# A change to a kernel

A Trainium2 kernel in raw Bass. Each change is traced through the code before it is run; then its result is given, and at the end why.

## The inputs

From the reference program:

~~~python
D_MODEL = 1024
BATCH = 1
SEQ = 256
DEPTH = 2
D_CONV = D_MODEL // 2
D_POOL = D_MODEL // 2
CONV_K = 31
POOL_WINDOWS = (2, 4, 8, 16)
N_POOL_GROUPS = len(POOL_WINDOWS)
POOL_GROUP = D_POOL // N_POOL_GROUPS
POOL_OUT_GROUP = D_MODEL // N_POOL_GROUPS
N_BRANCHES = 2
D_IN = 2 * D_CONV + D_POOL + N_BRANCHES * D_MODEL
N_EXPERT_GROUPS = 4
EXPERTS_PER_GROUP = 8
N_EXPERTS = N_EXPERT_GROUPS * EXPERTS_PER_GROUP
TOP_K = 2
D_EXPERT = D_MODEL // 4
N_MOD = 6
EPS = 1e-6
HEAD_DIM = 64
DIFF_HEADS = 4
DIFF_VDIM = 2 * HEAD_DIM
SB_HEADS = 8
DIFF_WIDTH = DIFF_HEADS * DIFF_VDIM
SB_WIDTH = SB_HEADS * HEAD_DIM
MIX_WIDTH = DIFF_WIDTH + SB_WIDTH
DIFF_QK = DIFF_HEADS * 2 * HEAD_DIM
SB_QK = SB_HEADS * HEAD_DIM
IN_WIDTH = 2 * DIFF_QK + DIFF_WIDTH + 2 * SB_QK + SB_WIDTH
Q_BLOCK = 128
PEER_HEADS = 8
N_KEYS = 128
N_EXPERTS_2 = N_KEYS * N_KEYS
PEER_TOPK = 16
HALF_Q = 128
QUERY_DIM = 2 * HALF_Q
TOKEN_CHUNK = 128
DEEPNORM_ALPHA = (2.0 * DEPTH) ** 0.25
LN_EPS = 1e-5
def setup_inputs(seed=0):
    out = dict(first_inputs(seed))
    for name, value in second_inputs(seed + 1).items():
        if name != "x":
            out[name + "_2"] = value
    return out
def setup_inputs(seed=0):
    import zlib
    import numpy as np
    out = dict(_drawn_inputs(seed))
    spreads = {}
    factors = {'conv_b': 3.312,
     'conv_ln_g': 2.701,
     'conv_ln_b': 4.582,
     'b_conv_out': 3.813,
     'b_router_group': 4.485,
     'b_router_expert': 4.693,
     'subln_g_2': 5.442}
    for name, (base, spread) in spreads.items():
        noise = np.random.default_rng([zlib.crc32(name.encode()), seed]).standard_normal(out[name].shape)
        drawn = base * np.exp(spread * noise) if base else spread * noise
        out[name] = __import__('jax').numpy.asarray(drawn.astype(out[name].dtype))
    for name, factor in factors.items():
        out[name] = (out[name] * factor).astype(out[name].dtype)
    return out
~~~

## The kernel

This version passes the check below. Parts that the changes do not touch are left out, as marked.

~~~python
import math
from contextlib import ExitStack
import concourse.bass as bass
import numpy as np
from concourse import mybir
F32 = mybir.dt.float32
BF16 = mybir.dt.bfloat16
F32R = mybir.dt.float32r
U32 = mybir.dt.uint32
ALU = mybir.AluOpType
ACT = mybir.ActivationFunctionType
AX = mybir.AxisListType
P = 128
D = 1024
T = 256
L = 2
KC = D // P
TH = T // P
CK = 31
DCONV = 512
CC = DCONV // P
NG, EPG = 4, 8
NE = NG * EPG
NR = NG + NE
EPS1, EPS2 = 1e-6, 1e-5
HD = 64
DH, SH = 4, 8
PH, PTOP, NK = 8, 16, 128
HP = PH * 2
NSEL = PH * PTOP
ALPHA = (2.0 * L) ** 0.25
NEG = -1.0e30
SLOTS = 3
TILE = 2048
HALF = TILE // 2
IN_T, POOL_T, CONV_T, OUT_T = 14, 1, 2, 4
J_IN = 0
J_POOL = J_IN + IN_T
J_CONV = J_POOL + POOL_T
J_OUT = J_CONV + CONV_T
J_MOE = J_OUT + OUT_T
TILES1 = J_MOE + 3 * NE
IN2_T, WO_T, WQ_T, KEY_T, U_T = 12, 4, 8, 1, NK // 2
J_WO = IN2_T
J_WQ = J_WO + WO_T
J_KEY = J_WQ + WQ_T
J_U = J_KEY + KEY_T
J_V = J_U + U_T
TILES2 = J_V + U_T
TILES = L * (TILES1 + TILES2)
HALVES1, HALVES2 = 2 * 3 * NE, 2 * 2 * U_T
C_V = 2 * U_T
ADA_G = 4
ADA_GROUPS = L * 6 * D // 256 // ADA_G
ADA_BUFS = 3
assert TILES1 % SLOTS == 0 and TILES2 % SLOTS == 0
HEAD = 10
G4 = T // 4
LB = 3
UN_POOL, UN_CONV, UN_OUT, UN_ROUT = 14, 18, 22, 26
UNITS1 = 27
UN_WO, UN_WQ, UN_SC, UN_U = 12, 16, 24, 32
# ... lines 63 to 66 left out
def columns(parts):
    at, out = 0, {}
    for name, n in parts:
        out[name] = (at, at + n)
        at += n
    return out, at
# ... lines 73 to 77 left out
COLC, NCOLC = columns([("final_g", KC), ("c", KC)])
def program(nc, w_ada, wstream, x_in, params1, params2, consts, inv_count, out):
    ctx = ExitStack()
    with ctx:
        def sb(name, shape, dt=F32):
            return ctx.enter_context(nc.sbuf_tensor(name, shape, dt))
        def sem(name):
            return ctx.enter_context(nc.semaphore(name))
        slot = [sb(f"slot{i}", [P, TILE]) for i in range(SLOTS)]
        w_hi = [sb(f"w_hi{i}", [P, HALF], F32R) for i in range(2)]
        w_lo = [sb(f"w_lo{i}", [P, HALF], F32R) for i in range(2)]
        arena = sb("arena", [P, NK, T])
# ... lines 90 to 103 left out
        eact = sb("eact", [P, 2, 2, T], F32R)
        lamb = sb("lamb", [P, 16])
        rsm = sb("rsm", [P, 16])
        REGION = nc.sbuf_usable_end // 32 * 32 - 4 * 2 * KC * T
        assert nc.sbuf_base <= REGION
        x_parts = nc.alloc_sbuf_tensor_at("x_parts", [P, 2, KC, T], F32R, offset=REGION)
        HOTS = 3
        hot = nc.alloc_sbuf_tensor_at("hot", [P, HOTS, 2, 4, P], F32, offset=REGION)
        gated_hot = nc.alloc_sbuf_tensor_at("gated_hot", [P, 2, 4, P], F32, offset=REGION + 4 * HOTS * 8 * P)
        x_hi, x_lo = x_parts[:, 0], x_parts[:, 1]
        act_hi = [x_parts[:, 0, b, :] for b in range(2)]
        act_lo = [x_parts[:, 1, b, :] for b in range(2)]
        def par(t, cols, name):
            a, b = cols[name]
            return t[:, a:b]
        def area(at, n):
            return arena[:, at:at + n, :]
        def flat(at, n):
            return arena[:, at:at + n, :].rearrange("p a b -> p (a b)")
        ADA_IN = [flat(32 * b, 32).rearrange("p (j k n) -> p j k n", j=ADA_G, k=KC) for b in range(ADA_BUFS)]
        ADA_SUM = [area(105 + ADA_G * b, ADA_G) for b in range(2)]
        SQ, H = area(0, 8), area(8, 8)
        UA, SG = area(16, 4), area(20, 4)
        GA, GB = area(24, 8), area(32, 8)
        YA, YB, MIX = area(40, 8), area(48, 8), area(56, 8)
        VPAD = flat(64, 5)[:, 0:CC * (T + CK - 1)].rearrange("p (c t) -> p c t", c=CC)
        UP, CV = area(69, 4), area(73, 4)
        PPAD = [flat(77 + 5 * i, 5)[:, 0:CC * (T + 16)].rearrange("p (c t) -> p c t", c=CC) for i in range(4)]
        PLD, INVC, TMP1 = area(97, 4), area(101, 4), area(105, 8)
        MEAN, VAR, RSTD = area(113, 1), area(114, 1), area(115, 1)
        CVN, CVS = area(116, 4), area(120, 4)
        RT = flat(73, 4)
        SGM, EACT, GU = area(77, 2), area(79, 2), area(81, 2)
        DIAG = flat(83, 1).rearrange("p (h t) -> p h t", h=TH)
        CMB = flat(84, 1)[:, 0:TH * NE].rearrange("p (h e) -> p h e", h=TH)
        DQ, DK, SQT, SKT = area(0, 4), area(4, 4), area(8, 4), area(12, 4)
        DV = flat(16, 4).rearrange("p (h n) -> p h n", h=TH)
        SV = flat(20, 4).rearrange("p (h n) -> p h n", h=TH)
        ALIBI = area(24, 8).rearrange("p (h b) t -> p h b t", h=DH)
        SCO = [area(32 + 2 * i, 2) for i in range(2)]
        EXO = [area(36 + 2 * i, 2) for i in range(2)]
        ATT = [area(40 + i, 1) for i in range(2)]
        ATT_T = area(42, 8).rearrange("p (h b) t -> p h b t", h=DH)
        DIFF, DSQ, DRS = area(50, 4), area(54, 4), area(58, 4)
        MIXT = area(62, 8)
        SW = 384
        ZS, NA, L1, LF, WW = (flat(70 + 6 * i, 6).rearrange("p (g t) -> p g t", g=4) for i in range(5))
        MASK = flat(100, 2)[:, 0:SW]
        YC, SQ2, TMP2 = area(0, 8), area(8, 8), area(16, 8)
        MEAN2, VAR2, RSTD2 = area(24, 1), area(25, 1), area(26, 1)
        QT = area(28, 16)
        SC = [flat(112 + 8 * h, 8).rearrange("p (s n) -> p s n", s=HP) for h in range(TH)]
        WORK = flat(64, 8).rearrange("p (s n) -> p s n", s=HP)
        CAND, CWORK = area(72, 8), area(80, 8)
        EQ = area(88, 8).rearrange("p (h j) (k a) -> p h j k a", h=PH, k=16)
        EQS = flat(88, 8).rearrange("p (s a) -> p s a", a=16)
        EQH = flat(88, 8).rearrange("p (h j a) -> p h j a", h=PH, j=16)
        TOPV = flat(96, 1).rearrange("p (s j) -> p s j", s=HP)
        TOPI = flat(97, 1).bitcast(U32).rearrange("p (s j) -> p s j", s=HP)
        TOPF = flat(98, 1).rearrange("p (h q j) -> p h q j", h=PH, q=2)
        BV = flat(99, 1)[:, 0:NSEL].rearrange("p (h j) -> p h j", h=PH)
        BP = flat(100, 1)[:, 0:NSEL].bitcast(U32)
        BPH = BP.rearrange("p (h j) -> p h j", h=PH)
        BA = flat(101, 1)[:, 0:NSEL].bitcast(U32)
        BB = flat(102, 1)[:, 0:NSEL].bitcast(U32)
        BF = flat(103, 1).rearrange("p (q s) -> p q s", q=2)
        BE = flat(104, 1).rearrange("p (t h j) -> p t h j", t=TH, h=PH)
        BS = flat(105, 1)[:, 0:TH * PH].rearrange("p (t h) -> p t h", t=TH)
        picks = flat(106, 3).rearrange("p (q t s) -> p q t s", q=3, t=TH)
        acc = ctx.enter_context(nc.psum_tensor("acc", [P, 4, 512], F32))
        lin = [ctx.enter_context(nc.psum_tensor(f"lin{i}", [P, 512], F32)) for i in range(LB)]
        stat = ctx.enter_context(nc.psum_tensor("stat", [P, 512], F32))
        accT = acc[:, :, :].rearrange("p b (c t) -> p (b c) t", c=2)
        G_PS, U_PS, C_PS = lin[0], lin[1], lin[2]
        w_loaded = [sem(f"w_loaded{i}") for i in range(SLOTS)]
        slot_free = [sem(f"slot_free{i}") for i in range(SLOTS)]
        hi_ready = sem("hi_ready")
        split_ready = sem("split_ready")
        half_done = sem("half_done")
# ... lines 183 to 226 left out
        def _(sp):
            sp.dma_start(cst[:, :], consts[:, :]).then_inc(small_loaded, 16)
            with sp.Fori(0, ADA_GROUPS // ADA_BUFS) as i:
                for b in range(ADA_BUFS):
                    sp.wait_ge(ada_free, i * ADA_BUFS + b + 1)
                    for j in range(ADA_G):
                        sp.dma_start(flat(32 * b + KC * j, KC), w_ada[i * (ADA_BUFS * ADA_G) + (b * ADA_G + j)])\
                          .then_inc(ada_loaded[b], 16)
            with sp.Fori(0, TILES // SLOTS) as i:
                for s in range(SLOTS):
                    sp.wait_ge(slot_free[s], i + 1)
                    sp.dma_start(slot[s][:, :], wstream[i * SLOTS + s]).then_inc(w_loaded[s], 16)
        @block.gpsimd
# ... lines 240 to 283 left out
        def _(pe):
            mm = nc.tensor.matmul
            def loaded(count, j):
                pe.wait_ge(w_loaded[j % SLOTS], (count + j // SLOTS + 1) * 16)
                return slot[j % SLOTS]
            def column_sum(value, src, n):
                pe.wait_ge(stat_in, value)
                for k in range(n):
                    last = mm(stat[:, 0:T], ones[:, :], src[:, k, :], start=(k == 0), stop=(k == n - 1))
                last.then_inc(stat_out, 1)
            def linear(count, j, rhs, unit, base_unit):
                w = loaded(count, j)
                pe.wait_ge(lin_free, base_unit + unit + 1)
                bank = lin[unit % LB]
                wv = w[:, :].rearrange("p (k n) -> p k n", k=KC)
                for n in range(2):
                    for k in range(KC):
                        last = mm(bank[:, n * T:(n + 1) * T], wv[:, k, n * P:(n + 1) * P], rhs[:, k, :],
                                  start=(k == 0), stop=(k == KC - 1))
                last.then_inc(slot_free[j % SLOTS], 1)
            for s in range(SLOTS):
                pe.sem_inc(slot_free[s], 1)
            pe.sem_inc(half_done, 2)
            pe.sem_inc(sums_used, 2)
# ... lines 308 to 311 left out
            def open_acc():
                for b in range(4):
                    mm(acc[:, b, :], zeros[:, :], zeros[:, 0:1].to_broadcast([P, 512]), start=True, stop=False)
            def close_acc(done):
                for b in range(4):
                    last = mm(acc[:, b, :], zeros[:, :], zeros[:, 0:1].to_broadcast([P, 512]), start=False, stop=True)
                last.then_inc(done, 1)
            def products(out, hi, lo, x, start, stop):
                n = len(x)
                for i, (cols_, (xh, xl)) in enumerate(x):
                    mm(out, hi[:, cols_], xh, start=(start and i == 0), stop=False)
                    mm(out, hi[:, cols_], xl, start=False, stop=False)
                    last = mm(out, lo[:, cols_], xh, start=False, stop=(stop and i == n - 1))
                return last
            def half_ready(rings, c, j0, parity):
                j = j0 + c // 2
                if c % 2 == 0:
                    pe.wait_ge(split_ready, parity + c // 2 + 1)
                else:
                    pe.wait_ge(slot_free[j % SLOTS], rings + j // SLOTS + 2)
                return w_hi[c % 2], w_lo[c % 2]
# ... lines 333 to 340 left out
            with pe.Fori(0, L) as l:
# ... lines 342 to 349 left out
                for g in range(CC):
                    pe.wait_ge(lin_free, units + UN_POOL + g + 1)
                    bank = lin[(UN_POOL + g) % LB]
                    for n in range(2):
                        last = mm(bank[:, n * T:(n + 1) * T], w[:, (2 * g + n) * P:(2 * g + n + 1) * P],
                                  PLD[:, g, :], start=True, stop=True)
                    last.then_inc(slot_free[J_POOL % SLOTS] if g == CC - 1 else part_done, 1)
                column_sum(l * 4 + 2, CV, CC)
                column_sum(l * 4 + 3, SQ, CC)
                pe.wait_ge(cvs_ready, l + 1)
                for j in range(CONV_T):
                    w = loaded(rings, J_CONV + j)[:, :].rearrange("p (k n) -> p k n", k=CC)
                    for half in range(2):
                        u = UN_CONV + 2 * j + half
                        pe.wait_ge(lin_free, units + u + 1)
                        for n in range(2):
                            for k in range(CC):
                                m = (2 * half + n) * P
                                last = mm(lin[u % LB][:, n * T:(n + 1) * T], w[:, k, m:m + P], CVS[:, k, :],
                                          start=(k == 0), stop=(k == CC - 1))
                        last.then_inc(slot_free[(J_CONV + j) % SLOTS] if half else part_done, 1)
                pe.wait_ge(mixed_ready, l + 1)
                for j in range(OUT_T):
# ... lines 373 to 381 left out
                last.then_inc(part_done, 1)
                pe.wait_ge(lin_free, units + UNITS1 + LB)
                open_acc()
                parity = l * (HALVES1 // 2)
                e0 = l * NE
                pe.wait_ge(h2_split, l + 1)
                def expert_in(c, i, e, bank, free):
                    pe.wait_ge(free, e + 1)
                    for n in range(2):
                        hi, lo = half_ready(rings + i, c + n, J_MOE, parity + i * 3)
                        x = [(slice(k * P, (k + 1) * P), (x_hi[:, k, :], x_lo[:, k, :])) for k in range(KC)]
                        products(bank[:, n * T:(n + 1) * T], hi, lo, x, True, True).then_inc(half_done, 1)
                def spread_weights(e):
                    pe.wait_ge(diag_ready, e + 1)
                    for th in range(TH):
                        last = mm(C_PS[:, th * P:(th + 1) * P], ones[:, :], DIAG[:, th, :], start=True, stop=True)
                    last.then_inc(up_done, 1)
                def expert_down(c, i, e):
                    pe.wait_ge(eact_ready, e + 2)
                    for half in range(2):
                        hi, lo = half_ready(rings + i, c + half, J_MOE, parity + i * 3)
                        for n in range(4):
                            x = [(slice(k * 512 + n * P, k * 512 + (n + 1) * P), (eact[:, 0, k, :], eact[:, 1, k, :]))
                                 for k in range(2)]
                            last = products(accT[:, 4 * half + n, :], hi, lo, x, False, False)
                        last.then_inc(half_done, 1)
# ... lines 408 to 418 left out
            with pe.Fori(0, L) as l:
# ... lines 420 to 423 left out
                for j in range(IN2_T):
                    if j in (4, 5, 10, 11):
# ... lines 426 to 428 left out
                        for th in range(TH):
                            for k in range(KC):
                                last = mm(lin[j % LB][:, th * T:(th + 1) * T], xT[:, k, th * P:(th + 1) * P],
                                          wv[:, k, :], start=(k == 0), stop=(k == KC - 1))
                        last.then_inc(slot_free[j % SLOTS], 1)
                    else:
                        linear(rings, j, xT, j, units)
                def scores(d):
                    b, h = divmod(d, DH)
                    if d >= 2:
                        pe.wait_ge(smax_ready, l * 8 + d - 1)
                    for m in range(2):
                        r = slice(m * HD, (m + 1) * HD)
                        last = mm(acc[:, 2 * (d % 2) + m, 0:(b + 1) * P], DQ[r, h, b * P:(b + 1) * P],
                                  DK[r, h, 0:(b + 1) * P], start=True, stop=True)
                    last.then_inc(sc_done, 1)
                pe.wait_ge(lin_free, units + IN2_T + LB)
                scores(0)
                scores(1)
# ... lines 448 to 502 left out
                for j in range(WQ_T):
                    linear(rings, J_WQ + j, xT, UN_WQ + j, units)
                pe.wait_ge(lin_free, units + UN_SC + LB)
                pe.wait_ge(x3_split, l + 1)
                w = loaded(rings, J_KEY)[:, :].rearrange("p (s n) -> p s n", s=HP)
                for s in range(8):
                    th, q = divmod(s, 4)
                    pe.wait_ge(lin_free, units + UN_SC + s + 1)
                    for a in range(4):
                        hp = 4 * q + a
                        last = mm(lin[(UN_SC + s) % LB][:, a * P:(a + 1) * P], QT[:, hp, th * P:(th + 1) * P],
                                  w[:, hp, :], start=True, stop=True)
                    last.then_inc(slot_free[J_KEY % SLOTS] if s == 7 else part_done, 1)
                parity = l * (HALVES2 // 2) + L * (HALVES1 // 2)
                x = [(slice(k * P, (k + 1) * P), (x_hi[:, k, :], x_lo[:, k, :])) for k in range(KC)]
                def u_tile(j, i):
                    pe.wait_ge(lin_free, units + i * SLOTS + (UN_U + j + 1))
                    for a in range(2):
                        hi, lo = half_ready(rings + i, 2 * j + a, J_U, parity + i * SLOTS)
                        products(lin[(UN_U + j) % LB][:, a * T:(a + 1) * T], hi, lo, x, True, True)\
                            .then_inc(half_done, 1)
# ... lines 524 to 537 left out
                def gate_group(g, i):
                    n = l * G4 + i * 6 + g
                    pe.wait_ge(scaled_hot, n + 1)
                    for t in range(4):
                        last = mm(acc[:, g % HOTS, t * P:(t + 1) * P], gated_hot[:, g % 2, t, :],
                                  hot[:, g % HOTS, 1, t, :], start=True, stop=True)
                    last.then_inc(g_done, 1)
# ... lines 545 to 551 left out
                def v_tile(j, i):
                    for a in range(2):
                        hi, lo = half_ready(rings + i, 2 * j + a, J_V, parity + i * SLOTS + U_T)
                        for n in range(KC):
                            last = products(accT[:, n, :], hi, lo,
                                            [(slice(n * P, (n + 1) * P), (act_hi[a], act_lo[a]))], False, False)
                        last.then_inc(half_done, 1)
# ... lines 559 to 566 left out
        def _(act):
            A = nc.scalar.activation
            def tile_through(rings, j):
                act.wait_ge(slot_free[j % SLOTS], rings + j // SLOTS + 2)
            def high_part(rings, c, j0, number, arena_col=None):
                j = j0 + c // 2
                act.wait_ge(w_loaded[j % SLOTS], (rings + j // SLOTS + 1) * 16)
                act.wait_ge(half_done, number + c + 1)
                if arena_col is not None:
                    A(act_hi[c % 2].unsqueeze(1), arena[:, bass.ds(arena_col, 1), :], ACT.Copy)
                A(w_hi[c % 2][:, :], slot[j % SLOTS][:, (c % 2) * HALF:(c % 2 + 1) * HALF], ACT.Copy)\
                    .then_inc(hi_ready, 1)
            def halves_done(number):
                act.wait_ge(half_done, number + 2)
            def unit1(l, u):
                part = {14: 1, 15: 2, 16: 3, UN_CONV: 4, UN_CONV + 2: 5, UN_ROUT: 6}
                if u in part:
                    act.wait_ge(part_done, l * PARTS1 + part[u])
                elif u < UN_POOL:
                    tile_through(l * (TILES1 // SLOTS), J_IN + u)
                elif u < UN_CONV:
                    tile_through(l * (TILES1 // SLOTS), J_POOL)
                elif u < UN_OUT:
                    tile_through(l * (TILES1 // SLOTS), J_CONV + (u - UN_CONV) // 2)
                else:
                    tile_through(l * (TILES1 // SLOTS), J_OUT + u - UN_OUT)
                return lin[u % LB]
            def unit2(l, u):
                count = l * (TILES2 // SLOTS) + L * TILES1 // SLOTS
                if UN_SC <= u < UN_SC + 7:
                    act.wait_ge(part_done, l * PARTS2 + (L * PARTS1 + u - UN_SC + 1))
                elif u < UN_WO:
                    tile_through(count, u)
                elif u < UN_WQ:
                    tile_through(count, J_WO + u - UN_WO)
                elif u < UN_SC:
                    tile_through(count, J_WQ + u - UN_WQ)
                else:
                    tile_through(count, J_KEY)
                return lin[u % LB]
            def root(value, src, dst):
                act.wait_ge(var_ready, value)
                A(dst, src, ACT.Sqrt).then_inc(std_ready, 1)
# ... lines 610 to 613 left out
            with act.Fori(0, L) as l:
# ... lines 615 to 648 left out
                root(l * 3 + 3, VAR, RSTD)
                A(RT[:, 0:TH * NR], unit1(l, UN_ROUT)[:, 0:TH * NR], ACT.Copy).then_inc(lin_free, 1)
                rings, number = l * (TILES1 // SLOTS), l * HALVES1
                high_part(rings, 0, J_MOE, number)
                high_part(rings, 1, J_MOE, number)
# ... lines 654 to 656 left out
                A(RT[:, 200:216], RT[:, 200:216], ACT.Exp).then_inc(re_ready, 1)
                def expert_silu(e, halves):
                    halves_done(halves)
                    act.wait_ge(eact_ready, l * NE + e + 1)
                    A(SGM, G_PS[:, :].rearrange("p (c t) -> p c t", c=2), ACT.Silu).then_inc(silu_done, 1)
                high_part(rings, 2, J_MOE, number)
                high_part(rings, 3, J_MOE, number)
                expert_silu(0, number + 2)
                high_part(rings, 4, J_MOE, number)
                with act.Fori(0, NE - 1) as i:
                    high_part(rings + i, 5, J_MOE, number + i * 6)
                    high_part(rings + i, 6, J_MOE, number + i * 6)
                    high_part(rings + i, 7, J_MOE, number + i * 6)
                    expert_silu(i + 1, number + i * 6 + 6)
                    high_part(rings + i, 8, J_MOE, number + i * 6)
                    high_part(rings + i, 9, J_MOE, number + i * 6)
                    high_part(rings + i, 10, J_MOE, number + i * 6)
                high_part(rings, HALVES1 - 1, J_MOE, number)
# ... lines 675 to 679 left out
            with act.Fori(0, L) as l:
# ... lines 681 to 683 left out
                for j in range(IN2_T):
# ... lines 685 to 688 left out
                    else:
                        dst = {0: DQ, 1: DK, 3: SQT, 4: SKT}[which][:, 2 * half:2 * half + 2]
                    A(dst, bank, ACT.Copy).then_inc(lin_free, 1)
                def soft(d):
                    b = d // DH
                    act.wait_ge(smax_ready, l * 8 + d + 1)
                    for m in range(2):
                        last = A(EXO[d % 2][:, m, 0:(b + 1) * P], SCO[d % 2][:, m, 0:(b + 1) * P], ACT.Exp,
                                 bias=rsm[:, 4 * (d % 2) + m:4 * (d % 2) + m + 1],
                                 accum_out=rsm[:, 4 * (d % 2) + 2 + m:4 * (d % 2) + 3 + m])
                    last.then_inc(e_ready, 1)
                def move(d):
                    b, h = divmod(d, DH)
                    act.wait_ge(tr_done, l * 8 + d + 1)
                    A(ATT_T[:, h, 0:b + 1, b * P:(b + 1) * P],
                      lin[d % 2][:, 0:(b + 1) * P].rearrange("p (k q) -> p k q", k=b + 1),
                      ACT.Copy).then_inc(tr_out, 1)
                soft(0)
                for d in range(8):
# ... lines 708 to 710 left out
                act.wait_ge(dpv_done, l + 1)
                A(DIFF, accT[:, 0:4, :], ACT.Copy).then_inc(dpv_out, 1)
                act.wait_ge(dvar_ready, l + 1)
                A(DRS, DRS, ACT.Sqrt).then_inc(dstd_ready, 1)
                for w4 in range(2):
# ... lines 716 to 723 left out
                    A(MIXT[:, 4 + 2 * w4:6 + 2 * w4], stat[:, :].rearrange("p (c t) -> p c t", c=2),
                      ACT.Copy).then_inc(spv_out, 1)
                for j in range(WO_T):
                    A(TMP2[:, 2 * j:2 * j + 2], unit2(l, UN_WO + j)[:, :].rearrange("p (c t) -> p c t", c=2),
                      ACT.Copy).then_inc(lin_free, 1)
                root(L * 3 + 1 + l * 2 + 1, VAR2, RSTD2)
                for j in range(WQ_T):
                    A(QT[:, 2 * j:2 * j + 2], unit2(l, UN_WQ + j)[:, :].rearrange("p (c t) -> p c t", c=2),
                      ACT.Copy).then_inc(lin_free, 1)
                for s in range(8):
                    th, q = divmod(s, 4)
                    A(SC[th][:, 4 * q:4 * q + 4, :],
                      unit2(l, UN_SC + s)[:, :].rearrange("p (a n) -> p a n", a=4),
                      ACT.Copy).then_inc(lin_free, 1)
                rings = l * (TILES2 // SLOTS) + L * TILES1 // SLOTS
                number = l * HALVES2 + L * HALVES1
                def gelu(j, i):
                    halves_done(number + i * 6 + (2 * j + 2))
                    A(arena[:, bass.ds(i * 6 + 2 * j, 2), :],
                      lin[(UN_U + j) % LB][:, :].rearrange("p (c t) -> p c t", c=2), ACT.Gelu).then_inc(lin_free, 1)
                def u_steps(i):
                    for s in range(SLOTS):
                        high_part(rings + i, 2 * s + 1, J_U, number + i * 6)
                        high_part(rings + i, 2 * s + 2, J_U, number + i * 6)
                        gelu(s, i)
                high_part(rings, 0, J_U, number)
# ... lines 750 to 756 left out
                A(picksT[:, 0:2, :], acc[:, 2, :].rearrange("p (q t) -> p q t", q=2), ACT.Copy)
                A(picksT[:, 2, :], acc[:, 3, 0:T], ACT.Copy).then_inc(ptr_out, 1)
                with act.Fori(HEAD, U_T // SLOTS) as i:
                    u_steps(i)
                high_part(rings, 2 * U_T - 1, J_U, number)
                gelu(U_T - 1, 0)
                def scale_group(g, i):
                    n = l * G4 + i * 6 + g
                    act.wait_ge(hot_ready, n + 1)
                    act.wait_ge(g_done, n + 1)
                    for t in range(4):
                        last = A(gated_hot[:, g % 2, t, :], hot[:, g % HOTS, 0, t, :], ACT.Identity,
                                 scale=picksT[:, 2, bass.ds(i * 24 + (4 * g + t), 1)])
                    last.then_inc(scaled_hot, 1)
# ... lines 771 to 776 left out
                with act.Fori(0, U_T // SLOTS) as i:
                    for c in range(2 * SLOTS):
                        high_part(rings + i, c, J_V, number + i * 6 + C_V, i * 6 + c)
                for c in range(U_T // SLOTS * 6, 2 * U_T):
                    high_part(rings, c, J_V, number + C_V, c)
                act.wait_ge(v_done, l + 1)
                A(TMP2, accT, ACT.Copy).then_inc(v_out, 1)
                root(L * 3 + 1 + l * 2 + 2, VAR2, RSTD2)
            act.wait_ge(final_ready, 1)
# ... lines 786 to 788 left out
        def _(dve):
            V = nc.vector
            TT, TS, STT = V.tensor_tensor, V.tensor_scalar, V.scalar_tensor_tensor
            def over(ap, n):
                return ap.to_broadcast([P, n, T])
            def rstd(sum_value, root_value, src_bank, n, eps, var, dst):
                dve.wait_ge(stat_out, sum_value)
                TS(var[:, 0, :], src_bank, 1.0 / n, eps, ALU.mult, ALU.add).then_inc(var_ready, 1)
                dve.wait_ge(std_ready, root_value)
                V.reciprocal(dst[:, 0, :], dst[:, 0, :])
                dve.drain()
            def squares(src, dst):
                TT(dst, src, src, ALU.mult).then_inc(stat_in, 1)
            def modulated(dst, gains, shifts):
                TT(dst, xT[:, :, :], over(RSTD, KC), ALU.mult)
                dve.drain()
                for k in range(KC):
                    if shifts is None:
                        TS(xT[:, k, :], dst[:, k, :], gains[:, k:k + 1], None, ALU.mult)
                    else:
                        TS(dst[:, k, :], dst[:, k, :], gains[:, k:k + 1], shifts[:, k:k + 1], ALU.mult, ALU.add)
            def low_part(c, j, number, arena_col=None):
                dve.wait_ge(hi_ready, number + c + 1)
                if arena_col is not None:
                    TT(act_lo[c % 2].unsqueeze(1), arena[:, bass.ds(arena_col, 1), :], act_hi[c % 2].bitcast(F32).unsqueeze(1),
                       ALU.subtract)
                TT(w_lo[c % 2][:, :], slot[j % SLOTS][:, (c % 2) * HALF:(c % 2 + 1) * HALF], w_hi[c % 2][:, :].bitcast(F32),
                   ALU.subtract).then_inc(slot_free[j % SLOTS] if c % 2 else split_ready, 1)
            dve.sem_inc(eact_ready, 1)
            dve.sem_inc(ada_free, ADA_BUFS)
# ... lines 819 to 841 left out
            with dve.Fori(0, L) as l:
                units = l * UNITS1
                def moved(u):
                    dve.wait_ge(lin_free, units + u + 1 + LB)
                squares(xT[:, :, :], SQ)
                rstd(l * 4 + 1, l * 3 + 1, stat[:, 0:T], D, EPS1, VAR, RSTD)
# ... lines 848 to 918 left out
                def r(a, *shape):
                    n = int(np.prod(shape))
                    v = RT[:, a:a + n]
                    if len(shape) == 2:
                        return v.rearrange("p (h n) -> p h n", h=shape[0])
                    if len(shape) == 3:
                        return v.rearrange("p (h g n) -> p h g n", h=shape[0], g=shape[1])
                    return v
# ... lines 927 to 936 left out
                def wide(ap, n):
                    return ap.unsqueeze(2).to_broadcast([P, TH, n])
# ... lines 939 to 1002 left out
                def diagonal(e):
                    for th in range(TH):
                        last = TS(DIAG[:, th, :], ident[:, :], CMB[:, th, bass.ds(e, 1)], None, ALU.mult)
                    last.then_inc(diag_ready, 1)
                def expert_act(e):
                    dve.wait_ge(silu_done, l * NE + e + 2)
                    dve.wait_ge(up_done, l * NE + e + 1)
                    TT(GU, SGM, U_PS[:, :].rearrange("p (c t) -> p c t", c=2), ALU.mult)
                    dve.drain()
                    TT(GU, GU, C_PS[:, 0:T].unsqueeze(1).to_broadcast([P, 2, T]), ALU.mult)
                    dve.drain()
                    V.tensor_copy(eact[:, 0], GU)
                    dve.drain()
                    TT(eact[:, 1], GU, eact[:, 0].bitcast(F32), ALU.subtract).then_inc(eact_ready, 1)
# ... lines 1017 to 1053 left out
            with dve.Fori(0, L) as l:
# ... lines 1055 to 1057 left out
                def moved2(u):
                    dve.wait_ge(lin_free, units + u + 1 + LB)
# ... lines 1060 to 1071 left out
                def shifted(d):
                    b, h = divmod(d, DH)
                    kv = (b + 1) * P
                    s = SCO[d % 2]
                    dve.wait_ge(sc_done, l * 8 + d + 1)
                    STT(s[:, :, 0:kv], acc[:, 2 * (d % 2):2 * (d % 2) + 2, 0:kv], HD ** -0.5,
                        ALIBI[:, h, b, 0:kv].unsqueeze(1).to_broadcast([P, 2, kv]), ALU.mult, ALU.add)
                    dve.drain()
                    a = 4 * (d % 2)
                    V.tensor_reduce(rsm[:, a:a + 2], s[:, :, 0:kv], AX.X, ALU.max)
                    dve.drain()
                    TS(rsm[:, a:a + 2], rsm[:, a:a + 2], -1.0, None, ALU.mult).then_inc(smax_ready, 1)
# ... lines 1084 to 1201 left out
                HEAD_C = HEAD * 6 - 1
                for c in range(HEAD_C):
                    low_part(c, J_U + c // 2, number)
                    next(work, None)
                    if c == HEAD_C - 12:
                        for _ in work:
                            pass
# ... lines 1209 to 1224 left out
                def hot_rows(g, i):
                    at = bass.ds(i * 24 + 4 * g, 4)
                    TT(hot[:, g % HOTS], iota[:, :].unsqueeze(1).unsqueeze(1).to_broadcast([P, 2, 4, P]),
                       picksT[:, 0:2, at].unsqueeze(3).to_broadcast([P, 2, 4, P]), ALU.is_equal)\
                        .then_inc(hot_ready, 1)
                def apply_gates(g, i):
                    dve.wait_ge(g_done, l * G4 + i * 6 + g + 3)
                    a = arena[:, :, bass.ds(i * 24 + 4 * g, 4)]
                    TT(a, a, acc[:, g % HOTS, :].rearrange("p (t n) -> p n t", t=4), ALU.mult)
                dve.wait_ge(ptr_out, l + 1)
                dve.wait_ge(lin_free, units + UNITS2 + LB)
                V.memset(lamb[:, 8:9], 0.0)
                for g in range(HOTS):
# ... lines 1238 to 1256 left out
            dve.drain().then_inc(final_ready, 1)
def rsm_wide(arena):
    return arena[:, 127, 0:2 * HD]
def kernel(**inputs):
# ... lines 1261 to 1264 left out
    def cols(v):
        return v.reshape(-1, P).T
    def rows(v):
        return np.broadcast_to(v.reshape(1, -1), (P, v.size))
    def k_tiles(w, order=None):
        n = w.shape[1] // 256
        t = w.reshape(-1, P, n, 256).transpose(2, 1, 0, 3).reshape(n, P, -1)
        return t if order is None else t[order]
    stream = np.zeros((TILES, P, TILE), f32)
    at = 0
    def put(t):
        nonlocal at
        stream[at:at + t.shape[0], :, 0:t.shape[2]] = t
        at += t.shape[0]
    def halved(t):
        return t.reshape(-1, P, KC, 2, P).transpose(0, 1, 3, 2, 4).reshape(-1, P, TILE)
# ... lines 1281 to 1328 left out
    for name in arrays:
        arrays[name] = np.ascontiguousarray(arrays[name])
        aps[name] = nc.dram_tensor(name, arrays[name].shape, F32, kind="ExternalInput").ap()
    out = nc.dram_tensor("out", (P, KC, T), F32, kind="ExternalOutput").ap()
# ... lines 1333 to 1336 left out
~~~

## The check

Each version is built for the chip and then run in the instruction-level simulator with its race detector on. The run must end, and the outputs must be finite and agree with the reference within bounds. A version can fail by a data race, a semaphore race, a deadlock, NaN or inf, wrong values, a read of memory that it has not written, or a refusal by the build. The simulator fills memory that was never written with NaN and refuses most reads of bytes that still belong to an earlier tile.

## Change 1, to the kernel above

~~~diff
--- before.py
+++ after.py
@@ -54,7 +54,7 @@
 ADA_GROUPS = L * 6 * D // 256 // ADA_G
 ADA_BUFS = 3
 assert TILES1 % SLOTS == 0 and TILES2 % SLOTS == 0
-HEAD = 10
+HEAD = 13
 G4 = T // 4
 LB = 3
 UN_POOL, UN_CONV, UN_OUT, UN_ROUT = 14, 18, 22, 26
@@ -153,9 +153,9 @@
         MEAN2, VAR2, RSTD2 = area(24, 1), area(25, 1), area(26, 1)
         QT = area(28, 16)
         SC = [flat(112 + 8 * h, 8).rearrange("p (s n) -> p s n", s=HP) for h in range(TH)]
-        WORK = flat(64, 8).rearrange("p (s n) -> p s n", s=HP)
-        CAND, CWORK = area(72, 8), area(80, 8)
-        EQ = area(88, 8).rearrange("p (h j) (k a) -> p h j k a", h=PH, k=16)
+        CAND = area(80, 8)
+        WORK = flat(88, 8).rearrange("p (s n) -> p s n", s=HP)
+        CWORK = area(88, 8)
         EQS = flat(88, 8).rearrange("p (s a) -> p s a", a=16)
         EQH = flat(88, 8).rearrange("p (h j a) -> p h j a", h=PH, j=16)
         TOPV = flat(96, 1).rearrange("p (s j) -> p s j", s=HP)
@@ -179,6 +179,8 @@
         slot_free = [sem(f"slot_free{i}") for i in range(SLOTS)]
         hi_ready = sem("hi_ready")
         split_ready = sem("split_ready")
+        act_lo_ready = sem("act_lo_ready")
+        hi_used = sem("hi_used")
         half_done = sem("half_done")
         ada_loaded = [sem(f"ada_loaded{i}") for i in range(ADA_BUFS)]
         ada_free, part_sums, sums_used = sem("ada_free"), sem("part_sums"), sem("sums_used")
@@ -304,6 +306,7 @@
             for s in range(SLOTS):
                 pe.sem_inc(slot_free[s], 1)
             pe.sem_inc(half_done, 2)
+            pe.sem_inc(hi_used, 2)
             pe.sem_inc(sums_used, 2)
             pe.sem_inc(g_done, 2)
             pe.wait_ge(consts_made, 1)
@@ -316,20 +319,29 @@
                 for b in range(4):
                     last = mm(acc[:, b, :], zeros[:, :], zeros[:, 0:1].to_broadcast([P, 512]), start=False, stop=True)
                 last.then_inc(done, 1)
-            def products(out, hi, lo, x, start, stop):
-                n = len(x)
-                for i, (cols_, (xh, xl)) in enumerate(x):
-                    mm(out, hi[:, cols_], xh, start=(start and i == 0), stop=False)
-                    mm(out, hi[:, cols_], xl, start=False, stop=False)
-                    last = mm(out, lo[:, cols_], xh, start=False, stop=(stop and i == n - 1))
-                return last
-            def half_ready(rings, c, j0, parity):
-                j = j0 + c // 2
+            def half_tile(rings, c, j0, pairs, outs, closed, x_low=None):
+                pe.wait_ge(hi_ready, pairs * 2 + c + 1)
+                hi, lo = w_hi[c % 2], w_lo[c % 2]
+                for out_, terms in outs:
+                    for i, (cols_, x) in enumerate(terms):
+                        mm(out_, hi[:, cols_], x[0], start=(closed and i == 0), stop=False)
+                if x_low is not None:
+                    pe.wait_ge(act_lo_ready, x_low)
+                for out_, terms in outs:
+                    for cols_, x in terms:
+                        last = mm(out_, hi[:, cols_], x[1], start=False, stop=False)
+                last.then_inc(hi_used, 1)
                 if c % 2 == 0:
-                    pe.wait_ge(split_ready, parity + c // 2 + 1)
+                    pe.wait_ge(split_ready, pairs + c // 2 + 2)
                 else:
+                    j = j0 + c // 2
                     pe.wait_ge(slot_free[j % SLOTS], rings + j // SLOTS + 2)
-                return w_hi[c % 2], w_lo[c % 2]
+                for out_, terms in outs:
+                    for i, (cols_, x) in enumerate(terms):
+                        last = mm(out_, lo[:, cols_], x[0], start=False, stop=(closed and i == len(terms) - 1))
+                last.then_inc(half_done, 1)
+            def whole_x(k):
+                return slice(k * P, (k + 1) * P), (x_hi[:, k, :], x_lo[:, k, :])
             with pe.Fori(0, ADA_GROUPS // 2) as i:
                 for b in range(2):
                     pe.wait_ge(part_sums, i * 2 + b + 1)
@@ -382,15 +394,14 @@
                 last.then_inc(part_done, 1)
                 pe.wait_ge(lin_free, units + UNITS1 + LB)
                 open_acc()
-                parity = l * (HALVES1 // 2)
+                pairs = l * (HALVES1 // 2)
                 e0 = l * NE
                 pe.wait_ge(h2_split, l + 1)
                 def expert_in(c, i, e, bank, free):
                     pe.wait_ge(free, e + 1)
                     for n in range(2):
-                        hi, lo = half_ready(rings + i, c + n, J_MOE, parity + i * 3)
-                        x = [(slice(k * P, (k + 1) * P), (x_hi[:, k, :], x_lo[:, k, :])) for k in range(KC)]
-                        products(bank[:, n * T:(n + 1) * T], hi, lo, x, True, True).then_inc(half_done, 1)
+                        half_tile(rings + i, c + n, J_MOE, pairs + i * 3,
+                                  [(bank[:, n * T:(n + 1) * T], [whole_x(k) for k in range(KC)])], True)
                 def spread_weights(e):
                     pe.wait_ge(diag_ready, e + 1)
                     for th in range(TH):
@@ -399,12 +410,10 @@
                 def expert_down(c, i, e):
                     pe.wait_ge(eact_ready, e + 2)
                     for half in range(2):
-                        hi, lo = half_ready(rings + i, c + half, J_MOE, parity + i * 3)
-                        for n in range(4):
-                            x = [(slice(k * 512 + n * P, k * 512 + (n + 1) * P), (eact[:, 0, k, :], eact[:, 1, k, :]))
-                                 for k in range(2)]
-                            last = products(accT[:, 4 * half + n, :], hi, lo, x, False, False)
-                        last.then_inc(half_done, 1)
+                        outs = [(accT[:, 4 * half + n, :],
+                                 [(slice(k * 512 + n * P, k * 512 + (n + 1) * P), (eact[:, 0, k, :], eact[:, 1, k, :]))
+                                  for k in range(2)]) for n in range(4)]
+                        half_tile(rings + i, c + half, J_MOE, pairs + i * 3, outs, False)
                 expert_in(0, 0, e0, G_PS, silu_done)
                 expert_in(2, 0, e0, U_PS, eact_ready)
                 spread_weights(e0)
@@ -513,14 +522,12 @@
                         last = mm(lin[(UN_SC + s) % LB][:, a * P:(a + 1) * P], QT[:, hp, th * P:(th + 1) * P],
                                   w[:, hp, :], start=True, stop=True)
                     last.then_inc(slot_free[J_KEY % SLOTS] if s == 7 else part_done, 1)
-                parity = l * (HALVES2 // 2) + L * (HALVES1 // 2)
-                x = [(slice(k * P, (k + 1) * P), (x_hi[:, k, :], x_lo[:, k, :])) for k in range(KC)]
+                pairs = l * (HALVES2 // 2) + L * (HALVES1 // 2)
                 def u_tile(j, i):
                     pe.wait_ge(lin_free, units + i * SLOTS + (UN_U + j + 1))
                     for a in range(2):
-                        hi, lo = half_ready(rings + i, 2 * j + a, J_U, parity + i * SLOTS)
-                        products(lin[(UN_U + j) % LB][:, a * T:(a + 1) * T], hi, lo, x, True, True)\
-                            .then_inc(half_done, 1)
+                        half_tile(rings + i, 2 * j + a, J_U, pairs + i * SLOTS,
+                                  [(lin[(UN_U + j) % LB][:, a * T:(a + 1) * T], [whole_x(k) for k in range(KC)])], True)
                 with pe.Fori(0, HEAD) as i:
                     for s in range(SLOTS):
                         u_tile(s, i)
@@ -551,11 +558,9 @@
                 open_acc()
                 def v_tile(j, i):
                     for a in range(2):
-                        hi, lo = half_ready(rings + i, 2 * j + a, J_V, parity + i * SLOTS + U_T)
-                        for n in range(KC):
-                            last = products(accT[:, n, :], hi, lo,
-                                            [(slice(n * P, (n + 1) * P), (act_hi[a], act_lo[a]))], False, False)
-                        last.then_inc(half_done, 1)
+                        outs = [(accT[:, n, :], [(slice(n * P, (n + 1) * P), (act_hi[a], act_lo[a]))]) for n in range(KC)]
+                        half_tile(rings + i, 2 * j + a, J_V, pairs + i * SLOTS + U_T, outs, False,
+                                  l * (2 * U_T) + i * (2 * SLOTS) + (2 * j + a + 1))
                 with pe.Fori(0, U_T // SLOTS) as i:
                     for s in range(SLOTS):
                         v_tile(s, i)
@@ -568,14 +573,20 @@
             A = nc.scalar.activation
             def tile_through(rings, j):
                 act.wait_ge(slot_free[j % SLOTS], rings + j // SLOTS + 2)
-            def high_part(rings, c, j0, number, arena_col=None):
+            def high_part(rings, c, j0, pairs, arena_col=None):
                 j = j0 + c // 2
+                number = pairs * 2
                 act.wait_ge(w_loaded[j % SLOTS], (rings + j // SLOTS + 1) * 16)
-                act.wait_ge(half_done, number + c + 1)
+                act.wait_ge(hi_used, number + c + 1)
+                if c % 2 == 0:
+                    act.wait_ge(split_ready, pairs + c // 2 + 1)
+                else:
+                    act.wait_ge(slot_free[(j - 1) % SLOTS], rings + (j - 1) // SLOTS + 2)
+                last = A(w_hi[c % 2][:, :], slot[j % SLOTS][:, (c % 2) * HALF:(c % 2 + 1) * HALF], ACT.Copy)
                 if arena_col is not None:
-                    A(act_hi[c % 2].unsqueeze(1), arena[:, bass.ds(arena_col, 1), :], ACT.Copy)
-                A(w_hi[c % 2][:, :], slot[j % SLOTS][:, (c % 2) * HALF:(c % 2 + 1) * HALF], ACT.Copy)\
-                    .then_inc(hi_ready, 1)
+                    act.wait_ge(half_done, number + c + 1)
+                    last = A(act_hi[c % 2].unsqueeze(1), arena[:, bass.ds(arena_col, 1), :], ACT.Copy)
+                last.then_inc(hi_ready, 1)
             def halves_done(number):
                 act.wait_ge(half_done, number + 2)
             def unit1(l, u):
@@ -648,9 +659,9 @@
                     last.then_inc(lin_free, 1)
                 root(l * 3 + 3, VAR, RSTD)
                 A(RT[:, 0:TH * NR], unit1(l, UN_ROUT)[:, 0:TH * NR], ACT.Copy).then_inc(lin_free, 1)
-                rings, number = l * (TILES1 // SLOTS), l * HALVES1
-                high_part(rings, 0, J_MOE, number)
-                high_part(rings, 1, J_MOE, number)
+                rings, pairs = l * (TILES1 // SLOTS), l * (HALVES1 // 2)
+                high_part(rings, 0, J_MOE, pairs)
+                high_part(rings, 1, J_MOE, pairs)
                 act.wait_ge(rl_ready, l * 2 + 1)
                 A(RT[:, 100:108], RT[:, 100:108], ACT.Exp).then_inc(re_ready, 1)
                 act.wait_ge(rl_ready, l * 2 + 2)
@@ -659,19 +670,19 @@
                     halves_done(halves)
                     act.wait_ge(eact_ready, l * NE + e + 1)
                     A(SGM, G_PS[:, :].rearrange("p (c t) -> p c t", c=2), ACT.Silu).then_inc(silu_done, 1)
-                high_part(rings, 2, J_MOE, number)
-                high_part(rings, 3, J_MOE, number)
-                expert_silu(0, number + 2)
-                high_part(rings, 4, J_MOE, number)
+                high_part(rings, 2, J_MOE, pairs)
+                high_part(rings, 3, J_MOE, pairs)
+                expert_silu(0, pairs * 2 + 2)
+                high_part(rings, 4, J_MOE, pairs)
                 with act.Fori(0, NE - 1) as i:
-                    high_part(rings + i, 5, J_MOE, number + i * 6)
-                    high_part(rings + i, 6, J_MOE, number + i * 6)
-                    high_part(rings + i, 7, J_MOE, number + i * 6)
-                    expert_silu(i + 1, number + i * 6 + 6)
-                    high_part(rings + i, 8, J_MOE, number + i * 6)
-                    high_part(rings + i, 9, J_MOE, number + i * 6)
-                    high_part(rings + i, 10, J_MOE, number + i * 6)
-                high_part(rings, HALVES1 - 1, J_MOE, number)
+                    high_part(rings + i, 5, J_MOE, pairs + i * 3)
+                    high_part(rings + i, 6, J_MOE, pairs + i * 3)
+                    high_part(rings + i, 7, J_MOE, pairs + i * 3)
+                    expert_silu(i + 1, pairs * 2 + i * 6 + 6)
+                    high_part(rings + i, 8, J_MOE, pairs + i * 3)
+                    high_part(rings + i, 9, J_MOE, pairs + i * 3)
+                    high_part(rings + i, 10, J_MOE, pairs + i * 3)
+                high_part(rings, HALVES1 - 1, J_MOE, pairs)
                 act.wait_ge(moe_done, l + 1)
                 for n in range(KC):
                     last = A(TMP1[:, n], accT[:, n, :], ACT.Identity, scale=mod[:, 5 * KC + n:5 * KC + n + 1])
@@ -736,17 +747,17 @@
                       unit2(l, UN_SC + s)[:, :].rearrange("p (a n) -> p a n", a=4),
                       ACT.Copy).then_inc(lin_free, 1)
                 rings = l * (TILES2 // SLOTS) + L * TILES1 // SLOTS
-                number = l * HALVES2 + L * HALVES1
+                pairs = l * (HALVES2 // 2) + L * (HALVES1 // 2)
                 def gelu(j, i):
-                    halves_done(number + i * 6 + (2 * j + 2))
+                    halves_done(pairs * 2 + i * 6 + (2 * j + 2))
                     A(arena[:, bass.ds(i * 6 + 2 * j, 2), :],
                       lin[(UN_U + j) % LB][:, :].rearrange("p (c t) -> p c t", c=2), ACT.Gelu).then_inc(lin_free, 1)
                 def u_steps(i):
                     for s in range(SLOTS):
-                        high_part(rings + i, 2 * s + 1, J_U, number + i * 6)
-                        high_part(rings + i, 2 * s + 2, J_U, number + i * 6)
+                        high_part(rings + i, 2 * s + 1, J_U, pairs + i * 3)
+                        high_part(rings + i, 2 * s + 2, J_U, pairs + i * 3)
                         gelu(s, i)
-                high_part(rings, 0, J_U, number)
+                high_part(rings, 0, J_U, pairs)
                 with act.Fori(0, HEAD - 1) as i:
                     u_steps(i)
                 act.wait_ge(bl_ready, l + 1)
@@ -758,7 +769,7 @@
                 A(picksT[:, 2, :], acc[:, 3, 0:T], ACT.Copy).then_inc(ptr_out, 1)
                 with act.Fori(HEAD, U_T // SLOTS) as i:
                     u_steps(i)
-                high_part(rings, 2 * U_T - 1, J_U, number)
+                high_part(rings, 2 * U_T - 1, J_U, pairs)
                 gelu(U_T - 1, 0)
                 def scale_group(g, i):
                     n = l * G4 + i * 6 + g
@@ -776,9 +787,9 @@
                 act.wait_ge(gated, l + 1)
                 with act.Fori(0, U_T // SLOTS) as i:
                     for c in range(2 * SLOTS):
-                        high_part(rings + i, c, J_V, number + i * 6 + C_V, i * 6 + c)
+                        high_part(rings + i, c, J_V, pairs + i * 3 + U_T, i * 6 + c)
                 for c in range(U_T // SLOTS * 6, 2 * U_T):
-                    high_part(rings, c, J_V, number + C_V, c)
+                    high_part(rings, c, J_V, pairs + U_T, c)
                 act.wait_ge(v_done, l + 1)
                 A(TMP2, accT, ACT.Copy).then_inc(v_out, 1)
                 root(L * 3 + 1 + l * 2 + 2, VAR2, RSTD2)
@@ -811,10 +822,12 @@
                 dve.wait_ge(hi_ready, number + c + 1)
                 if arena_col is not None:
                     TT(act_lo[c % 2].unsqueeze(1), arena[:, bass.ds(arena_col, 1), :], act_hi[c % 2].bitcast(F32).unsqueeze(1),
-                       ALU.subtract)
+                       ALU.subtract).then_inc(act_lo_ready, 1)
+                dve.wait_ge(half_done, number + c + 1)
                 TT(w_lo[c % 2][:, :], slot[j % SLOTS][:, (c % 2) * HALF:(c % 2 + 1) * HALF], w_hi[c % 2][:, :].bitcast(F32),
                    ALU.subtract).then_inc(slot_free[j % SLOTS] if c % 2 else split_ready, 1)
             dve.sem_inc(eact_ready, 1)
+            dve.sem_inc(split_ready, 1)
             dve.sem_inc(ada_free, ADA_BUFS)
             V.memset(zeros[:, :], 0.0).then_inc(zeros_made, 1)
             dve.wait_ge(small_loaded, 16)
@@ -1204,8 +1217,7 @@
                     low_part(c, J_U + c // 2, number)
                     next(work, None)
                     if c == HEAD_C - 12:
-                        for _ in work:
-                            pass
+                        assert next(work, "done") == "done"
                         dve.drain().then_inc(bl_ready, 1)
                 dve.wait_ge(be_ready, l + 1)
                 V.tensor_reduce(BS, BE, AX.X, ALU.add)
~~~

### Trace

1. Hunks in order.
 - HEAD goes from 10 to 13. It sets the Fori bounds on pe and act, and HEAD_C on dve.
 - WORK, CAND, CWORK move: CAND to area 80..87, WORK and CWORK both to 88..95, over EQS/EQH. The name EQ is removed.
 - New semaphores act_lo_ready and hi_used; pe adds 2 to hi_used.
 - products/half_ready are replaced by half_tile (hi pass, low-activation pass, lo pass) and whole_x. expert_in, expert_down, u_tile, v_tile call it.
 - high_part waits hi_used and split_ready/slot_free in place of half_done before the w_hi write, and writes act_hi after w_hi.
 - low_part adds a half_done wait and an act_lo_ready increment; dve seeds split_ready by 1.
 - The `for _ in work` drain becomes an assert that work is exhausted.

2. Accumulation order. Closed case: `start=(closed and i == 0)` on the first hi matmul, `stop` on the last lo one. u_tile and expert_in have one out per half_tile, and each out owns half of a bank. Half 0 finishes before half 1 starts, so half 1's first_mm clears bits over half 0's finished columns. The PSUM page says bits are cleared, not data, and nothing adds to half 0 afterwards. v_tile and expert_down pass closed False on accT after open_acc, so no first_mm occurs between. Sums are the same three products reordered.

3. split_ready counts. The seed is 1. Even half c of pair q (global pair number pairs + c//2) is split by increment q+1, value q+2 with the seed. half_tile waits `pairs + c // 2 + 2`, which matches. high_part for even c waits `pairs + c // 2 + 1`, meaning pair q-1's even w_lo is written, so dve has finished reading w_hi[0] of pair q-1. For q=0 the seed meets 1. Can different increments meet it? dve issues both the seed and the later increments, in order. The first wait at 1 is met by the seed alone, since split 0 needs hi_ready 1, which needs this wait.

4. Odd c in high_part waits `slot_free[(j - 1) % SLOTS], rings + (j - 1) // SLOTS + 2`, which is odd half of tile j-1. J_MOE = 14+1+2+4 = 21, which is 0 mod 3. For c=1, j=21: slot (20)%3 = 2, value rings + 6 + 2. Tile 20 is the last OUT tile, whose slot_free[2] comes from pe; it was waited for by the OUT units already. For tile 21+, dve increments. In phase 2, J_U = 12+4+8+1 = 25, so c=1 uses j-1=24: slot 0, value rings+10, given by the key tile's last matmul (J_KEY=24, s==7). Act already passed unit2(UN_SC+7) on that value. For V, J_V=89, j-1=88 is U tile 63. TILES1 = 21+96 = 117, rings 39 per layer; TILES2 = 25+128 = 153, rings 51. Totals fit. With `j` fixed at trace and i added to rings, `(j-1)//SLOTS` where `j % SLOTS` is 0 is one ring lower; consistent.

5. Is slot_free exceeded or ambiguous? One slot's increments come from pe or dve, one per tile, each gated by a load that follows the previous increment. The exact values stay.

6. hi_used: seed 2, high_part waits number+c+1 with number = pairs*2. Half n needs n+1 = 2 + (n-1), so n-1 hi passes done, i.e. half n-2 has released w_hi[n%2]. dve's read of w_hi for half n-2 is covered by step 4's waits: even n by split pair q-1, odd n by slot_free of the previous tile. Both readers are covered.

7. hi_ready and the pe wait: `pairs * 2 + c + 1`. Half n's high_part gives value n+1, as dve's old wait `number + c + 1` agrees. HALVES1=192, HALVES2=256; pairs l*96 and l*128+2*96. Right.

8. w_lo reuse: dve waits half_done number+c+1 before the w_lo write. half_done seed 2, so half n-2's lo pass is done. The act_lo write sits before that wait. Is act_lo[c%2] still read by pe for half n-2? Its reader is the x[1] pass with hi, then hi_used; and act_hi for half n was written after act waited half_done number+c+1, before hi_ready. dve waits hi_ready n+1, so half n-2 is wholly done. In V, act_hi of half n-2 is read by the lo pass and by dve's low_part; dve's subtraction for n-2 precedes act_lo_ready, which pe waits before half_done. Closed by `act.wait_ge(half_done, number + c + 1)`.

9. Does the w_hi write reach act's completion before hi_ready? In V, `last` is the act_hi activation, so hi_ready is attached to it. The w_hi activation earlier on the same engine carries no increment. ScalarE is strict FIFO per the page, and the earlier code had two activations with the increment on the second, reversed. Completion is in order there; the old act_hi relied on the same. The page speaks of a strict FIFO queue; it states no separate write fence. In-order completion is what the increment needs, and sizes are 1024 columns then 256. A smaller later one could overtake only if the pipe did.

10. act_lo_ready value: l*128 + i*6 + 2j+a+1. dve increments once per V half, 2*U_T = 128 per layer. v_tile's tail call is unseen but i for c=126,127 may be (0, j=63) or similar; either gives 127 and 128 for the two halves. x_low is waited with one incrementer, dve.

11. Deadlock in V at half n: act writes w_hi after hi_used (n-1), then act_hi after half n-2 fully done; hi_ready; dve act_lo, then w_lo; pe. Half n-2's lo pass needs dve's low_part n-2, which needs hi_ready n-1 and half_done for n-4. No cycle. x_parts at the U to V change: act_hi aliases x_hi blocks 0,1. Act writes act_hi for V only after `act.wait_ge(gated, l + 1)`, after hot groups which share REGION too; gated comes at the end of dve's gating.

12. Phase boundary with the old order: expert phase. Act: high 0..3, expert_silu(0) waits half_done pairs*2+2+2 =4, i.e. halves 0 and 1 done. dve low_part order unseen, but each now waits half_done for n-2. dve's expert_act sits between; does low_part c block on a half that pe does only after expert_act? pe's order: in(0), in(2), spread, then loop with probably in(c=6), in.. and down(c=4). The down of expert e uses halves 4,5 and needs eact_ready. Act's high_part(5), (6), (7), then silu of the next. Suppose pe order is in 6,7 or down first. Global indexes should be consumed in order, because w_hi alternates and high_part is ordered 5,6,7: half 6 needs hi_used of half 4 done. So down(4) precedes in(6). low_part(6) needs half 4 done, which needs eact for e, which needs dve expert_act(e). If dve issues low_part(6) before expert_act(e), the old code would also stall: hi_ready for 6 needed half_done of 4. So the new dve wait adds nothing stronger than old hi_ready implied.

13. The new high_part waits: odd c waits slot_free of tile j-1, an earlier dve low_part c-2; earlier half_done for c-2 implied that too. So each new wait is implied by the old one, and no new cycle arises.

14. expert_silu(0, pairs*2+2) equals the old number+2. SGM/eact unaffected. In the expert loop, eact reuse: dve writes eact for e+1 after up_done, which is on spread after the earlier down? Formerly down e ended before in e+1, on pe's program order; up_done e+1 follows. Still so.

15. HEAD 13: pe `Fori(0, HEAD)`, then unseen transposes, then Fori(HEAD, 21). act: HEAD-1 = 12 trips, then bl_ready, then unseen, then Fori(HEAD, 21). U_T=64, 64//3=21. HEAD_C = 77 low_parts; drain at c=65. Arena columns: gelu in the head writes arena i*6+2j. Trip 12's steps write up to 6*12+5 = 77, so columns 0..77. With HEAD 10, columns up to 59. Act's first Fori covers i 0..11, columns 0..71, before bl_ready. The remaining trip (unseen, lines 750 to 756) probably peels i=HEAD-1, columns 72..77, around the bl_ready wait.

16. Which selection buffers lie below 72? WORK was 64..71 and CAND 72..79; moved to 88 and 80. QT at 28..43 is read by pe's score matmuls before U. Act writes columns 72..77 after bl_ready, and 0..71 before. Old: HEAD 10, columns 0..53 before bl_ready, WORK at 64 untouched. New 72 clears CAND at 80. Later columns 78+ follow ptr_out, after picks use.

17. WORK/CWORK sharing with EQS/EQH at 88..95: WORK is used in the per-score top16, CWORK in candidate top16, EQS/EQH in lookups. Is any live across another? dve is one engine and the pipeline generator is unseen (routing, top16). WORK for th=1 might interleave with EQ of th=0 only if work orders so; within a single generator th loops run sequentially. CAND built from sums, then CWORK copy with match_replace, then EQS on positions: CWORK dead by then. Same-engine hazards depend on drains in unseen lines; overlap between CWORK's last read and EQS's write is a WAR on one engine. The deciding lines are left out. EQ removal: uses of EQ, if any in combined, are unseen; the diff shows no other hunk there, so a surviving use would raise a NameError. EQ is a 5-D view; CAND could be built through its own rearrangement. Printed lines show no use.

18. The assert: `assert next(work, "done") == "done"` at c = 65, after 66 calls to next at c = 0..65. If work yields fewer than or equal to 65 or 66 items, exhausted: passes. With HEAD 10 the equivalent c was 47, with leftovers flushed by the loop. The author chose 13 so the work fits; the count is in unseen lines. A failure would be a build refusal.

19. bl_ready late: dve at c=65 signals; act needs bl_ready after 12 trips, having issued high parts up to 12*6 = 72. dve's low_part 65 needs hi_ready 66; fine. dve continues low_parts to c=76, needing hi_ready 77 from act, which needs the peeled trip after bl_ready. Old: HEAD_C-12 = 47, act issued to 54. Same offset (72-65 = 7, 54-47 = 7). pe's low-half progress: act's gelu of trip 11 needs half 71 done, needing dve low_part 71, after bl_ready. No cycle.

20. Weighed up. The printed protocol closes: every new wait has a seeded, single-engine counter, and the buffers w_hi, w_lo, act_hi and act_lo have all readers covered. The riskiest access is act's early w_hi overwrite, closed by `act.wait_ge(hi_used, number + c + 1)` for pe and the split_ready/slot_free waits for dve. What remains open is the hidden count behind the assert, and hidden use of EQ or the shared 88..95 area. The forecast is a pass.

Verdict before the run: it passes the check (chance of passing: 77 in 100).

### Result

The version passed the check.

## Why change 1 passed

A near version failed with a data race:

~~~text
RaceCondition: Single-core race (core 0)
READ(w_hi0) without proper synchronization with prior op WRITE(w_hi0) which is Activation instruction #55, but this READ is only synchronized with Activation instructions through #52.
Prior Instruction I-3207 : ACT Activation wait:S[hi_used]>=R[Activation_tmp_3204] out=[dt.float32r@w_hi0_set:[[1024, 128], [1, 1024]]] in=[dt.float32@slot2_set:[[2048, 128], [1, 1024]], 0, 1, 0] func=ActivationFunctionType.Copy  update:S[hi_ready]++1
[cut]
~~~

From that version to this one (the hunks that bear on the fault; 5 others are left out):

~~~diff
--- before.py
+++ after.py
@@ -333,5 +333,5 @@
                 last.then_inc(hi_used, 1)
                 if c % 2 == 0:
-                    pe.wait_ge(split_ready, pairs + c // 2 + 1)
+                    pe.wait_ge(split_ready, pairs + c // 2 + 2)
                 else:
                     j = j0 + c // 2
@@ -574,8 +574,13 @@
             def tile_through(rings, j):
                 act.wait_ge(slot_free[j % SLOTS], rings + j // SLOTS + 2)
-            def high_part(rings, c, j0, number, arena_col=None):
+            def high_part(rings, c, j0, pairs, arena_col=None):
                 j = j0 + c // 2
+                number = pairs * 2
                 act.wait_ge(w_loaded[j % SLOTS], (rings + j // SLOTS + 1) * 16)
                 act.wait_ge(hi_used, number + c + 1)
+                if c % 2 == 0:
+                    act.wait_ge(split_ready, pairs + c // 2 + 1)
+                else:
+                    act.wait_ge(slot_free[(j - 1) % SLOTS], rings + (j - 1) // SLOTS + 2)
                 last = A(w_hi[c % 2][:, :], slot[j % SLOTS][:, (c % 2) * HALF:(c % 2 + 1) * HALF], ACT.Copy)
                 if arena_col is not None:
@@ -823,4 +828,5 @@
                    ALU.subtract).then_inc(slot_free[j % SLOTS] if c % 2 else split_ready, 1)
             dve.sem_inc(eact_ready, 1)
+            dve.sem_inc(split_ready, 1)
             dve.sem_inc(ada_free, ADA_BUFS)
             V.memset(zeros[:, :], 0.0).then_inc(zeros_made, 1)
~~~

The change lets the Scalar engine refill `w_hi[c % 2]` before PE's lo pass over the same half is done. That buffer has two readers: PE's matmuls, and the Vector engine's subtraction in `low_part`. `hi_used` is incremented by PE alone (after two seeds), and in `half_tile` before PE waits for that half's split, so it says nothing about that half's subtraction.

In this version the missing order is supplied by `act.wait_ge(split_ready, pairs + c // 2 + 1)` for even halves and by the wait on `slot_free[(j - 1) % SLOTS]` for odd ones. At even half n = 2q, with the seed of 1, the value means all q earlier even subtractions are finished, so half n-2 is released. `dve.sem_inc(split_ready, 1)` makes the first wait passable, and PE's count rises to `+ 2` to match.

The near version lacked exactly these waits. Its message shows the writer, an Activation into `w_hi0` whose printed wait is on `hi_used`, and a read synchronized through #52 but not #55. The reader is cut off; `hi_used` covers PE's earlier reads, which leaves the Vector subtraction, and the waits added on that subtraction's increments removed the fault. The rule comes from the message and the code: an overwrite must be ordered after every reader.

In the earlier kernel `half_done` protected it: in `half_ready` PE waited for the split before any of that half's products. The hidden `work` count met the new assert in this build. A chip was not run.

The trace in hindsight. The forecast was right. Step 6 decided it: it named the second reader of `w_hi` and closed it through the waits counted in steps 3 and 4, the very waits the near version lacked. Three steps hold a false sentence, none of which changes the forecast. Step 12 says that the down of expert e uses halves 4 and 5; `expert_silu(i + 1, pairs * 2 + i * 6 + 6)` reads the next expert's gate once six halves are done, so halves 4 and 5 are that gate and the down comes after them. Step 14 says that down e ended before in e+1, which for the same reason does not hold for the gate of e+1. Step 20 says that every new wait has a seeded, single-engine counter; the diff gives `act_lo_ready` no seed, and PE and the Vector engine both increment `slot_free`. Steps 12, 14, 15, 17, 18 and parts of 10 and 11 rested on left-out lines, and step 9 leaned partly on the earlier code for activation completion order. The pass settles, for the build and simulator only, that `work` is exhausted in time, that no surviving `EQ` use breaks the build, and that sharing area 88 to 95 raised no fault.

To carry over. When a buffer is released for refill earlier than before, list every engine that reads it and find a wait for each. A counter incremented after one engine's reads does not cover another engine's read that the old, later wait had covered indirectly, unless the incrementing engine has itself waited for that read before the increment.
